# A change to a kernel

A Trainium2 kernel in Tile. Each change is traced through the code before it is run; then its result is given, and at the end why.

## The inputs

From the reference program:

~~~python
D_MODEL = 1024
BATCH = 1
SEQ = 256
DEPTH = 2
N_MEM = 256
HEAD_DIM = 64
ROPE_THETA = 500000.0
ROPE_FRACTION = 4
RMS_EPS = 1e-6
NEG_INF = -1e30
TINY = 1e-20
DSA_HEADS = 8
DSA_IDX_HEADS = 8
DSA_IDX_DIM = 32
DSA_TOPK = 256
DSA_QBLOCK = 128
MOBA_HEADS = 8
MOBA_BLOCK = 256
MOBA_TOPK = 3
MOBA_QBLOCK = 32
NSA_HEADS = 16
NSA_GROUPS = 4
NSA_CMP_LEN = 32
NSA_CMP_STRIDE = 16
NSA_SEL_LEN = 64
NSA_SEL_TOPK = 16
NSA_WINDOW = 512
NSA_QBLOCK = 32
NSA_FORCE = 1e4
MEM_HEADS = 4
MEM_HEAD_DIM = 128
D_FF = ((8 * D_MODEL + 3 * 256 - 1) // (3 * 256)) * 256
AB_SIZES = (DSA_HEADS * HEAD_DIM, HEAD_DIM, HEAD_DIM, DSA_IDX_HEADS * DSA_IDX_DIM, DSA_IDX_DIM, DSA_IDX_HEADS, MOBA_HEADS * HEAD_DIM, MOBA_HEADS * HEAD_DIM, MOBA_HEADS * HEAD_DIM)
AB_WIDTH = sum(AB_SIZES)
AB_MIX_WIDTH = (DSA_HEADS + MOBA_HEADS) * HEAD_DIM
C_SIZES = (NSA_HEADS * HEAD_DIM,) + (NSA_GROUPS * HEAD_DIM,) * 6 + (NSA_HEADS * 3,)
C_WIDTH = sum(C_SIZES)
C_MIX_WIDTH = NSA_HEADS * HEAD_DIM
def setup_inputs(seed=0):
    out = dict(first_inputs(seed))
    for name, value in second_inputs(seed + 1).items():
        if name != "x":
            out[name + "_2"] = value
    return out
def setup_inputs(seed=0):
    import zlib
    import numpy as np
    out = dict(_drawn_inputs(seed))
    spreads = {}
    factors = {'norm_mem': 8.0,
     'norm_mem_src': 8.0,
     'dsa_q_norm': 8.0,
     'dsa_k_norm': 8.0,
     'moba_q_norm': 8.0,
     'moba_k_norm': 6.549,
     'nsa_q_norm': 8.0,
     'nsa_kcmp_norm': 8.0,
     'nsa_ksel_norm': 8.0,
     'nsa_kwin_norm': 8.0,
     'nsa_cmp_pos_k': 8.0,
     'mem_q_norm': 8.0,
     'mem_k_norm': 8.0,
     'norm1_g_2': 3.481,
     'pool_scale_2': 8.0,
     'conv_b_2': 14.545,
     'rg_b_r_2': 44.74,
     'rg_b_i_2': 64.0,
     'norm2_g_2': 12.571,
     'router_group_b_2': 28.091,
     'router_expert_b_2': 44.747,
     'norm_f_g_2': 8.164}
    for name, (base, spread) in spreads.items():
        noise = np.random.default_rng([zlib.crc32(name.encode()), seed]).standard_normal(out[name].shape)
        drawn = base * np.exp(spread * noise) if base else spread * noise
        out[name] = jnp.asarray(drawn.astype(out[name].dtype))
    for name, factor in factors.items():
        out[name] = (out[name] * factor).astype(out[name].dtype)
    return out
~~~

## The kernel

This version passes the check below. Parts that the changes do not touch are left out, as marked.

~~~python
import numpy as np
from contextlib import ExitStack
import concourse.bass as bass
import concourse.tile as tile
from concourse import mybir
FT = mybir.dt.float32
FR = mybir.dt.float32r
BF = mybir.dt.bfloat16
I32 = mybir.dt.int32
AF = mybir.ActivationFunctionType
OP = mybir.AluOpType
AX = mybir.AxisListType
S = 256
D = 1024
KT = 8
EPS = 1e-6
NEG = -1e30
SENT = -3e38
# ... lines 19 to 33 left out
    def __init__(self, t):
        self.t = t
    def __getitem__(self, ix):
        p, k, c = ix
        h = self.t[0].shape[1]
        return self.t[k // h][p, k % h, c]
# ... lines 40 to 46 stand in the diff
        self.tc, self.a, self.out, self.plan, self.stop = tc, a, out, plan, stop
        self.nc = tc.nc
        self.dry = plan is None
        self.order = []
        self.n_get = 0
        self.n_dma = 0
        self.n_split = 0
        self.free = 0
# ... lines 55 to 60 left out
        if not self.dry:
            self.first_raw = next((j for j, (_, sp) in enumerate(plan) if not sp), len(plan))
    def wsrc(self, key):
        name, idx, r0, nk, c0, nc_ = key
        w = self.a[name]
        for i in idx:
            w = w[i]
        return w[r0:r0 + nk * 128, c0:c0 + nc_].rearrange("(k p) n -> p k n", p=128)
    def _dma(self, j):
        key = self.plan[j][0]
        nk, n = key[3], key[5]
        pool = self.raw if self.n0 is None or (j - self.n0) % (self.RAW + self.RAW2) >= self.RAW2 else self.raw2
        t = pool.tile([128, nk, n], FT, tag="raw", name=f"raw{j}")
        self.nc.sync.dma_start(t, self.wsrc(key))
        self.rawt[j] = t
    def _split(self, j, half):
# ... lines 77 to 81 left out
        nk, n = key[3], key[5]
        h = nk // 2
        raw = self.rawt[j][:, half * h:(half + 1) * h, :]
# ... lines 85 to 87 left out
        self.nc.vector.tensor_tensor(lo, raw, hi, op=OP.subtract)
# ... lines 89 to 94 left out
    def wget(self, name, idx, r0, nk, c0, n, split=True):
        key = (name, tuple(idx), r0, nk, c0, n)
        if self.dry:
            self.order.append((key, split))
            return (NULL, NULL) if split else NULL
        i = self.n_get
        assert self.plan[i] == (key, split), (i, self.plan[i], key)
        self.n_get += 1
        self.free = max(self.free, i - 1)
        self.prefetch(2 * i + 1 + self.AHEAD)
        return self.spl.pop(i)
# ... lines 106 to 128 left out
        self.raw2 = pool
# ... lines 130 to 166 left out
    def run(self, gen):
        for c in gen:
            self.tick(c)
    def bank(self, name="b"):
        return self.ps.tile([128, 512], FT, tag="b", name=name)
    def mm(self, out, lhsT, rhs, start, stop):
        self.nc.tensor.matmul(out, lhsT, rhs, start=start, stop=stop, skip_group_check=True)
    def mm3(self, out, xh, xl, wh, wl, start, stop):
        self.mm(out, xh, wh, start, False)
        self.mm(out, xh, wl, False, False)
        self.mm(out, xl, wh, False, stop)
    def bcast_load(self, dst, src_row, n):
        self.nc.sync.dma_start(dst, bass.AP(tensor=src_row.tensor, offset=src_row.offset, ap=[[0, 128], [1, n]])
                                 if not self.dry else NULL)
    def small_load(self, dst, src):
        self.nc.sync.dma_start(dst, src)
    def rstd(self, dst, ss, width, n):
# ... lines 184 to 198 stand in the diff
                V.tensor_tensor(o[:, hs], xf[t][:, hs], gain[:, hs], op=OP.mult)
            for h in range(2):
                hs = slice(512 * h, 512 * h + 512)
                V.tensor_scalar(o[:, hs], o[:, hs], rs[:, t:t + 1], None, op0=OP.mult)
            xs.append(o)
        return xs
    def split_T(self, xs, name, mid=None, dst=None):
        nc = self.nc
        if dst:
            hi, lo = dst
        else:
            hi = self.xt.tile([128, KT, S], FR, tag="xth", name=name + "h")
            lo = self.xt.tile([128, KT, S], FR, tag="xtl", name=name + "l")
        for t in range(2):
            for h in range(2):
                b = self.bank("xT")
                for k in range(4):
                    kk = h * 4 + k
                    nc.tensor.transpose(b[:, k * 128:(k + 1) * 128], xs[t][:, kk * 128:(kk + 1) * 128], self.ident)
                bv = b.rearrange("p (k n) -> p k n", k=4)
                dh = hi[:, 4 * h:4 * h + 4, t * 128:(t + 1) * 128]
                nc.scalar.activation(dh, bv, AF.Copy)
                nc.vector.tensor_tensor(lo[:, 4 * h:4 * h + 4, t * 128:(t + 1) * 128], bv, dh, op=OP.subtract)
            if t == 0 and mid:
                mid((hi, lo))
        return hi, lo
    def proj_x(self, xT, name, idx, c0, n, epi, nk=4):
        hi, lo = xT
        banks = [self.bank("pj0"), self.bank("pj1")]
        for c in range(KT // nk):
            wh, wl = self.wget(name, idx, c * nk * 128, nk, c0, n)
            for t in range(2):
                ts_ = slice(t * 128, (t + 1) * 128)
                for k in range(nk):
                    kk = c * nk + k
# ... lines 234 to 237 left out
    def first_proj(self, xs, hname, name, idx, c0, n, epi):
        w = [self.wget(name, idx, c * 512, 4, c0, n) for c in range(2)]
        def one(xT, t):
            ts_ = slice(t * 128, (t + 1) * 128)
# ... lines 242 to 247 left out
        xT = self.split_T(xs, hname, lambda xT: one(xT, 0))
        one(xT, 1)
        return xT
    def new_y(self):
        return [[self.bank("y"), self.bank("y")], [self.bank("y"), self.bank("y")]]
    def outp(self, y, xh, xl, name, idx, r0, nk, start, stop, ts=(0, 1), hold=None):
        if hold:
            wh, wl = hold[0]
        else:
            wh, wl = self.wget(name, idx, r0, nk, 0, D)
            if hold is not None:
                hold.append((wh, wl))
        for t in ts:
            ts_ = slice(t * 128, (t + 1) * 128)
            for h in range(2):
                hs = slice(h * 512, (h + 1) * 512)
                for k in range(nk):
                    self.mm3(y[t][h], xh(k)[:, ts_], xl(k)[:, ts_], wh[:, k, hs], wl[:, k, hs],
                             start and k == 0, stop and k == nk - 1)
                    yield 3 * 512 / 2400.0
# ... lines 268 to 275 left out
    def head_norm(self, srcs, nh, dh, gain, dst):
        nc = self.nc
        ss = self.sm.tile([128, 2, 16], FT, tag="hss", name="hss", bufs=2)
        n = nh * dh
        hv = lambda a: a.rearrange("p (h d) -> p h d", h=nh)
        for t in range(len(srcs)):
            scr = self.wk.tile([128, 512], FT, tag="hsc", name="hsc", bufs=1)
# ... lines 283 to 320 left out
    def fr(self, b):
        return b if self.dry else b.bitcast(FR)
# ... lines 323 to 353 left out
    def consts(self):
        nc, a, cp, V = self.nc, self.a, self.cp, self.nc.vector
        self.x = cp.tile([128, 2, D + 1], FT, name="x")
        self.xr = [self.x[:, t, :] for t in range(2)]
        nc.sync.dma_start(self.x[:, 0, :D], a["x"][0][0:128, :])
        self.g0 = self.gain_row("norm_mix", 0)
        nc.sync.dma_start(self.x[:, 1, :D], a["x"][0][128:256, :])
        pi_ = cp.tile([128, 2], I32, name="pi_")
        nc.scalar.dma_start(pi_, a["positions"].rearrange("b (t p) -> p (b t)", p=128))
        hp = self.hp = cp.tile([128, 1024], FT, name="hp")
        src = a["head_gains"]
        nc.scalar.dma_start(hp, bass.AP(tensor=src.tensor, offset=src.offset, ap=[[0, 128], [1, 1024]]) if not self.dry else NULL)
        self.preload()
        V.memset(self.x[:, :, D:], 0.032)
        self.mhalf = cp.tile([128, 16], FT, name="mhalf")
        V.memset(self.mhalf, -0.5)
        jp = self.jp = cp.tile([128, 128], I32, name="jp")
        nc.gpsimd.iota(jp, pattern=[[1, 128]], base=0, channel_multiplier=-1)
        self.ident = cp.tile([128, 128], FT, name="ident")
        V.tensor_scalar(self.ident, jp, 0.0, None, op0=OP.is_equal)
        self.identb = cp.tile([128, 128], BF, name="identb")
        V.tensor_scalar(self.identb, jp, 0.0, None, op0=OP.is_equal)
        self.identr = cp.tile([128, 128], FR, name="identr")
        V.tensor_copy(self.identr, self.ident)
        self.diag01 = cp.tile([128, 128], FT, name="diag01")
        V.tensor_scalar(self.diag01, jp, 0.0, None, op0=OP.is_le)
        self.caus1 = cp.tile([128, 256], FT, name="caus1")
        V.memset(self.caus1[:, :128], 0.0)
        self.diagf = self.caus1[:, 128:]
        V.tensor_scalar(self.diagf, jp, 0.0, NEG, op0=OP.is_gt, op1=OP.mult)
        self.diagb = cp.tile([128, 128], BF, name="diagb")
        V.tensor_copy(self.diagb, self.diagf)
# ... lines 386 to 392 stand in the diff
          "nsa_ksel_norm", "nsa_kwin_norm")
    def hgain(self, n):
        i = self.HG.index(n)
        return self.hp[:, 64 * i:64 * i + 64]
    TS = {"ks": "ka", "kw": "kb", "qn": "qa"}
    def tables(self, which):
        V, cp = self.nc.vector, self.tp
        cs, sn = self.cs, self.sn
        def tab(name, g, o=0, hf=8):
            C = cp.tile([128, 2, 2 * hf], FT, tag=f"rC{self.TS.get(name, name)}", name=f"rC{name}")
            Sg = cp.tile([128, 2, 2 * hf], FT, tag=f"rS{self.TS.get(name, name)}", name=f"rS{name}")
            gb = lambda c: g[:, None, c:c + hf].to_broadcast([128, 2, hf])
            c_, s_ = cs[:, :, o:o + hf], sn[:, :, o:o + hf]
            if g is None:
# ... lines 407 to 415 left out
            self.rt[name] = (C, Sg)
        def kgain(name, q, k, keep=16):
            g = cp.tile([128, 64], FT, tag=f"g{self.TS.get(name, name)}", name=f"g{name}")
            V.scalar_tensor_tensor(g, self.hgain(k), 0.125, self.hgain(q), op0=OP.mult, op1=OP.mult)
            if keep:
                V.memset(g[:, :keep], 1.0)
                k8 = cp.tile([128, 16], FT, tag="k8", name=f"k8{name}")
# ... lines 423 to 439 left out
        g = self.gp.tile([128, D], FT, tag="gain", name="gain")
        self.bcast_load(g, src, D)
        return g
    def rope_base(self, pi_):
        nc, cp, V = self.nc, self.cp, self.nc.vector
        NF = 12
# ... lines 446 to 448 left out
        fr = cp.tile([128, NF], FT, name="fr")
# ... lines 450 to 459 left out
        V.tensor_scalar(k, k, MAGIC, None, op0=OP.subtract)
# ... lines 461 to 470 left out
        V.tensor_tensor(k, k, r, op=OP.min)
# ... lines 472 to 497 left out
    def mixer_ab(self):
        nc, at = self.nc, self.at
        xs = self.norm_tok(self.xr, self.g0)
# ... lines 501 to 525 left out
        xT = self.first_proj(xs, "h0", "ab_w_in", (0,), 512, 424, epi_idx)
# ... lines 527 to 532 left out
                tmp = self.wk.tile([128, D + 1], FT, tag="xs", name="qktmp", bufs=3)[:, :D].rearrange("p (t n) -> p t n", t=2)
# ... lines 534 to 559 left out
        for t in (1, 0):
            N = 256 if t else 128
# ... lines 562 to 566 left out
                rl = self.wk.tile([128, D + 1], FT, tag="scr", name="rl", bufs=1)
# ... lines 568 to 575 left out
        for r in range(8):
            for t in range(2):
                m8 = mx[:, 2 * r + t, :]
# ... lines 579 to 590 left out
        class Unit:
# ... lines 592 to 594 left out
            def s(u):
# ... lines 596 to 615 left out
                u.nm = K.sm.tile([128, 2], FT, tag="nm", name="nm", bufs=4)
                u.sm = K.sm.tile([128, 2], FT, tag="se", name="se", bufs=4)
# ... lines 618 to 636 left out
            def c(u):
# ... lines 638 to 641 left out
                for k in range(2):
                    for w in (u0[0], u):
                        es = slice(64 * w.e, 64 * w.e + 64)
# ... lines 645 to 667 left out
    def mixer_nsa(self):
        nc, at, K, F, done = self.nc, self.at, self, self.fillers, self.done
        self.tables("nsa")
        xs = self.norm_tok(self.xr, self.gain_row("norm_mix", 1))
# ... lines 672 to 678 left out
        nc.gpsimd.iota(ip, pattern=[[-128, 2], [0, 2], [16, 15]], base=31, channel_multiplier=-1)
        nc.vector.tensor_scalar(cmpb, ip, 0.0, NEG, op0=OP.is_gt, op1=OP.mult)
# ... lines 681 to 692 left out
        def cmp_gen(j):
            s = "kv"[j]
            if True:
                wd = [self.wk.tile([128, D + 1], FT, tag="xs", name="w1d", bufs=3)[:, :D].rearrange("p (l e) -> p l e", e=64)
                      for _ in range(2)]
# ... lines 698 to 709 left out
                xg = self.wk.tile([128, D + 1], FT, tag="scr", name="xg", bufs=1)[:, :960].rearrange("p (l g n) -> p l g n", l=32, g=2)
                for q in range(2):
                    src = cs[:, :, 16 * q:16 * q + 240].rearrange("p g (n l) -> p g n l", l=16)
                    dst = xg[:, 16 * q:16 * q + 16].rearrange("p l g n -> p g n l")
# ... lines 714 to 786 left out
                tmp = self.wk.tile([128, D + 1], FT, tag="xs", name="nqt", bufs=3)[:, :D].rearrange("p (t n) -> p t n", t=2)
# ... lines 788 to 806 left out
        xT = self.first_proj(xs, "h1", "nsa_w_in", (0,), 0, 512, q0_epi)
        xh, xl = xT
# ... lines 809 to 855 left out
        class Unit:
# ... lines 857 to 859 left out
            def s(u):
# ... lines 861 to 863 left out
                N = 256 if t else 128
# ... lines 865 to 871 left out
                u.nm = K.sm.tile([128, 2], FT, tag="nm", name="nm", bufs=4)
# ... lines 873 to 884 left out
                    PTs[u.h] = K.wk.tile([128, D + 1], FT, tag="xs", name="PT", bufs=3)[:, :768].rearrange("p (r n) -> p r n", r=2)
# ... lines 886 to 899 left out
            def c(u):
# ... lines 901 to 907 left out
                es = [slice(0, 64), slice(64, 128)]
# ... lines 909 to 947 left out
        V = self.nc.vector
        ms = []
        for t in range(2):
            m = self.wk.tile([128, D + 1], FT, tag="xs", name="memx", bufs=3)
# ... lines 952 to 955 left out
    def mem_kv(self, i):
        nc, mp, V = self.nc, self.mp, self.nc.vector
# ... lines 958 to 964 left out
        def piece(c):
            wh, wl = self.wget("mem_w_kv", (i,), 0, 8, 256 * c, 256)
            b = self.bank("kv")
            for t in range(2):
                ts_ = slice(t * 128, (t + 1) * 128)
# ... lines 970 to 973 left out
            bs = [b[:, t * 256:(t + 1) * 256] for t in range(2)]
# ... lines 975 to 990 left out
    def mem_attn(self, i):
        nc, at, K = self.nc, self.at, self
        xs = self.norm_tok(self.xr, self.gain_row("norm_mem", i))
# ... lines 994 to 1011 left out
        hold = [[], []]
        class Unit:
            def __init__(u, h, t):
                u.h, u.t = h, t
            def s(u):
# ... lines 1017 to 1020 left out
                u.nm = K.sm.tile([128, 2], FT, tag="nm", name="nm", bufs=4)
                u.sm = K.sm.tile([128, 2], FT, tag="se", name="se", bufs=4)
# ... lines 1023 to 1035 left out
            def c(u):
                ts_ = slice(u.t * 128, (u.t + 1) * 128)
# ... lines 1038 to 1052 left out
    def ffn(self, i):
        nc, at = self.nc, self.at
        g = self.gain_row("norm_ffn", i)
        xs = self.norm_tok(self.xr, g)
        xh, xl = self.split_T(xs, "hf")
# ... lines 1058 to 1060 left out
        for j in range(NG):
            if True:
                bs = [self.bank("gu"), self.bank("gu")]
# ... lines 1064 to 1080 left out
            if j == NG - 1:
                two = (prev, cur)
                hold = [[], []]
# ... lines 1084 to 1093 left out
    def block2(self):
        nc, at, wk = self.nc, self.at, self.wk
        xs = self.norm_tok(self.xr, self.gain_row("norm1_g_2", 0))
# ... lines 1097 to 1100 left out
        rw = at.tile([128, 2, 8, 64], FT, name="rw")
# ... lines 1102 to 1105 left out
        V = nc.vector
        V.tensor_scalar(s0, lam, -1.0, None, op0=OP.mult)
        V.tensor_tensor(s1, s0, lam, op=OP.min)
        nc.scalar.activation(s1, s1, AF.Exp)
        V.tensor_scalar(s2, s1, 2.0, None, op0=OP.add)
        V.reciprocal(s2, s2)
        V.tensor_tensor(s1, s1, s2, op=OP.mult)
        V.tensor_tensor(s2, s1, s1, op=OP.mult)
# ... lines 1114 to 1117 left out
        V.tensor_tensor(s3, s3, s1, op=OP.mult)
        V.tensor_scalar(s0, s0, 0.0, None, op0=OP.max)
        V.scalar_tensor_tensor(s0, s3, 2.0, s0, op0=OP.mult, op1=OP.add)
        V.tensor_scalar(s1, s0, 8.0, None, op0=OP.mult)
# ... lines 1122 to 1124 left out
        nc.gpsimd.iota(ic, pattern=[[0, 4], [1, 16]], base=1, channel_multiplier=0, allow_small_or_imprecise_dtypes=True)
# ... lines 1126 to 1128 left out
        xh, xl = self.split_T(xs, "hz")
        def wst(name, c0, nk, epi, mh=None, ml=None, per=2):
# ... lines 1131 to 1154 left out
        def gates(c):
            for m in (2 * c, 2 * c + 1):
                b = self.bank("rg")
                for j in range(2):
                    for e in range(2):
                        es = slice(64 * e, 64 * e + 64)
# ... lines 1161 to 1173 left out
        u = w4(wk.tile([128, D + 1], FT, tag="xs", name="pu", bufs=3))
# ... lines 1175 to 1184 left out
        V.tensor_tensor(flat(i_), flat(i_), flat(xc), op=OP.mult)
        V.tensor_tensor(flat(a2), flat(r_), flat(r_), op=OP.mult)
        V.scalar_tensor_tensor(flat(T_), flat(a2), 1.0, flat(T_), op0=OP.add, op1=OP.mult)
        nc.scalar.activation(flat(T_), flat(T_), AF.Sqrt)
        V.tensor_tensor(flat(T_), flat(T_), flat(i_), op=OP.mult)
# ... lines 1190 to 1192 left out
        A = w4(wk.tile([128, D + 1], FT, tag="xs", name="pA", bufs=3))
        B = w4(wk.tile([128, D + 1], FT, tag="scr", name="pB", bufs=1))
# ... lines 1195 to 1208 left out
        def pool_mm():
            for g in range(4):
# ... lines 1211 to 1215 left out
                nc.scalar.activation(yah[:, g, :], t, AF.Copy)
                V.tensor_tensor(yal[:, g, :], t, yah[:, g, :], op=OP.subtract)
        def act_evac(dst, fn):
            def mk(c):
                def epi(q, b):
                    nc.scalar.activation(dst[:, 2 * c:2 * c + 2, :], v2(b), fn)
# ... lines 1222 to 1229 left out
        V.tensor_tensor(flat(hs), flat(hs), flat(gate), op=OP.mult)
        nc.scalar.activation(flat(yh), flat(hs), AF.Copy)
        V.tensor_tensor(flat(yl), flat(hs), flat(yh), op=OP.subtract)
# ... lines 1233 to 1241 left out
        mg = at.tile([128, 8, S], FT, tag="T", name="mg")
        for c in range(2):
            def epi(q, b, c=c):
                o = slice(4 * c + 2 * q, 4 * c + 2 * q + 2)
                V.tensor_tensor(mg[:, o, :], ga[:, o, :], v2(b), op=OP.mult)
            wst("proj_a_2", 512 * c, 4, epi, yah, yal, per=4)
# ... lines 1248 to 1255 stand in the diff
                    V.tensor_tensor(t, gb[:, o, :], v2(b), op=OP.mult)
                    V.tensor_tensor(mg[:, o, :], mg[:, o, :], t, op=OP.add)
# ... lines 1258 to 1385 stand in the diff
                b = self.bank("xg")
                for kk in range(2):
                    k = 2 * k2 + kk
# ... lines 1389 to 1395 stand in the diff
                if k2 % 2:
                    V.tensor_copy(xg[:, 2 * k2:2 * k2 + 2, :], ov)
# ... lines 1398 to 1413 stand in the diff
                    w = [self.wget(nm, (0, e0 + e), 512 * c, 4, 0, 512, split=False) for e in range(2)]
                    for k in range(4):
                        for e in range(2):
                            self.mm(o[es[e], :], xg[:, 4 * c + k, sl[e]], w[e][:, k, :], c == 0 and k == 0, c == 1 and k == 3)
            hg = mo.tile([128, 512], FT, tag="hg", name="hg", bufs=2)
# ... lines 1419 to 1458 stand in the diff
        rv = nc.values_load(cnti[0:1, 0:1], min_val=0, max_val=S)
# ... lines 1460 to 1478 stand in the diff
                        w = ow().rearrange("p (k n) -> p k n", k=2)
                        nc.sync.dma_start(w, self.wsrc((nm, (0, e), 256 * c, 2, 0, 512)))
                        for k in range(2):
# ... lines 1482 to 1508 stand in the diff
        P = lambda name, **k: tc.tile_pool(name=name, **k)
        with ExitStack() as ctx:
            E = ctx.enter_context
            self.cp = E(P("cp", bufs=1))
            self.sm = E(P("sm", bufs=2))
            self.gp = E(P("gp", bufs=1))
# ... lines 1515 to 1518 left out
            if not self.front(P):
                for t in range(2):
                    self.nc.sync.dma_start(self.out[0][t * 128:(t + 1) * 128, :], self.x[:, t, :D])
                return
            with P("mo", bufs=1, reuse_waits="tile") as self.at, P("raw2", bufs=self.RAW2, reuse_waits="tile") as raw2:
                self.open_raw2(raw2)
                self.moe()
    def front(self, P):
        with P("wk", bufs=2) as self.wk, P("xt", bufs=2) as self.xt, P("split", bufs=self.NSPLIT) as self.split:
# ... lines 1528 to 1545 left out
            with P("at", bufs=1) as self.at:
                self.block2()
                self.g2 = self.gain_row("norm2_g_2", 0)
# ... lines 1549 to 1551 left out
def body(tc, a, out, stop=None):
# ... lines 1553 to 1558 left out
_INS = ['x', 'mem', 'positions', 'norm_mix', 'norm_mem', 'norm_mem_src', 'norm_ffn', 'ab_w_in', 'ab_w_out',
        'nsa_w_in', 'nsa_w_out', 'mem_w_q', 'mem_w_kv', 'mem_w_o', 'ffn_w_in', 'ffn_w_out', 'norm1_g_2', 'w_in_2',
        'proj_a_2', 'proj_b_2', 'w_out_2', 'norm2_g_2', 'exp_w_gate_2', 'exp_w_up_2', 'exp_w_down_2', 'norm_f_g_2']
def layout(inputs):
    I = {k: np.asarray(v) for k, v in inputs.items()}
    out = {n: np.ascontiguousarray(I[n]) for n in _INS}
    out["head_gains"] = np.concatenate([I[n].reshape(-1) for n in Kern.HG + ("mem_q_norm", "mem_k_norm")])
    out["cmp_w1"] = np.ascontiguousarray(np.stack(
        [I[f"nsa_cmp_w1_{s}"][0].reshape(32, 64, 64).transpose(1, 0, 2) for s in "kv"]))
    out["cmp_w2"] = np.ascontiguousarray(np.stack([I[f"nsa_cmp_w2_{s}"][0] for s in "kv"], axis=1))
    out["cmp_pos"] = np.ascontiguousarray(np.stack([I[f"nsa_cmp_pos_{s}"][0].T for s in "kv"], axis=1))
    rows = [I["conv_w_2"][0, j] for j in range(4)] + [I[n][0] for n in ("conv_b_2", "rg_b_r_2", "rg_b_i_2", "rg_lambda_2")]
    rows.append(np.concatenate([I["pool_scale_2"][0]] * 2))
    out["chan_params"] = np.ascontiguousarray(np.stack(rows).reshape(9, 8, 128).transpose(2, 0, 1))
    out["pool_w_t"] = np.ascontiguousarray(I["pool_w_2"][0].transpose(1, 0, 2))
    rg = np.stack([I["rg_w_r_2"][0], I["rg_w_i_2"][0]]).reshape(2, 8, 2, 64, 64)
# ... lines 1575 to 1581 stand in the diff
    from concourse.bass_utils import run_bass_kernel_spmd as _run
    nc = _bacc.Bacc("TRN2", target_bir_lowering=False, num_devices=1)
    arrays, args = {}, {}
    for name, arr in layout(inputs).items():
        arrays[f"in_{name}_dram"] = arr
        args[name] = nc.dram_tensor(f"in_{name}_dram", arr.shape, mybir.dt.from_np(arr.dtype),
                                    kind="ExternalInput").ap()
    out = nc.dram_tensor("out_0_dram", (1, S, D), FT, kind="ExternalOutput").ap()
# ... lines 1590 to 1593 left out
~~~

## The check

Each version is built for the chip and then run in the instruction-level simulator with its race detector on. The run must end, and the outputs must be finite and agree with the reference within bounds. A version can fail by a data race, a semaphore race, a deadlock, NaN or inf, wrong values, a read of memory that it has not written, or a refusal by the build. The simulator fills memory that was never written with NaN and refuses most reads of bytes that still belong to an earlier tile. Tile gives a tile its slot at its first write; tiles of one tag take their slots in the order in which the code first writes them, while other ready work may be reordered; a deadlock over slots is found when the kernel is built.

## Change 1, to the kernel above

~~~diff
--- before.py
+++ after.py
@@ -40,7 +40,7 @@
 class Kern:
     MANUAL = ()
     RAW = 3
-    RAW2 = 9
+    RAW2 = 11
     AHEAD = 2
     NSPLIT = 4
     def __init__(self, tc, a, out, plan, stop=None):
@@ -184,15 +184,15 @@
         nc = self.nc
         nc.gpsimd.tensor_scalar(dst, ss, 1.0 / width, EPS, op0=OP.mult, op1=OP.add)
         nc.gpsimd.tensor_tensor(dst, dst, self.mhalf[:, :n], op=OP.pow)
-    def norm_tok(self, xf, gain, outs=None):
+    def norm_tok(self, xf, gain, outs=None, scr=None):
         nc, V = self.nc, self.nc.vector
         ss = self.sm.tile([128, 2], FT, tag="nss", name="nss", bufs=2)
         rs = self.sm.tile([128, 2], FT, tag="nrs", name="nrs", bufs=2)
         xs = []
         for t in range(2):
             o = outs[t] if outs else self.wk.tile([128, D + 1], FT, tag="xs", name="xs", bufs=3)
-            scr = self.wk.tile([128, D + 1], FT, tag="scr", name="scr", bufs=1)
-            nc.scalar.activation(scr, xf[t], AF.Square, scale=1.0 / 32, accum_out=ss[:, t:t + 1])
+            junk = scr if scr else self.wk.tile([128, D + 1], FT, tag="scr", name="scr", bufs=1)
+            nc.scalar.activation(junk, xf[t], AF.Square, scale=1.0 / 32, accum_out=ss[:, t:t + 1])
             nc.gpsimd.tensor_tensor(rs[:, t:t + 1], ss[:, t:t + 1], self.mhalf[:, :1], op=OP.pow)
             for h in range(2):
                 hs = slice(512 * h, 512 * h + 512)
@@ -386,7 +386,8 @@
         self.rope_base(pi_)
         self.tables("ab")
         self.rwt = cp.tile([128, KT, 20], FT, name="rwt")
-        self.rb = cp.tile([20, 1], FT, name="rb")
+        self.rb = cp.tile([1, 20], FT, name="rb")
+        self.warm = cp.tile([128, 1], FT, name="warm")
         nc.sync.dma_start(self.rwt, a["router_w"])
         nc.sync.dma_start(self.rb, a["router_b"])
     HG = ("dsa_q_norm", "dsa_k_norm", "moba_q_norm", "moba_k_norm", "nsa_q_norm", "nsa_kcmp_norm",
@@ -1248,8 +1249,12 @@
         mh = self.xt.tile([128, 8, S], FR, tag="xth", name="mgh")
         ml = self.xt.tile([128, 8, S], FR, tag="xtl", name="mgl")
         y = None
-        for c in range(5):
-            if c < 4:
+        hold = [[], []]
+        def out2(q, ts=(0, 1), hold=None):
+            self.run(self.outp(y, lambda k: mh[:, 2 * q + k, :], lambda k: ml[:, 2 * q + k, :],
+                               "w_out_2", (0,), 256 * q, 2, q == 0, q == 3, ts, hold))
+        for c in range(4):
+            if True:
                 def epi(q, b, c=c):
                     o = slice(2 * c, 2 * c + 2)
                     t = at.tile([128, 2, S], FT, tag="gt", name="gt", bufs=1)
@@ -1258,128 +1263,89 @@
                     nc.scalar.activation(mh[:, o, :], mg[:, o, :], AF.Copy)
                     V.tensor_tensor(ml[:, o, :], mg[:, o, :], mh[:, o, :], op=OP.subtract)
                 wst("proj_b_2", 256 * c, 8, epi, yh, yl)
-            if c >= 1:
-                q = c - 1
-                if y is None:
-                    y = self.new_y()
-                self.run(self.outp(y, lambda k: mh[:, 2 * q + k, :], lambda k: ml[:, 2 * q + k, :],
-                                   "w_out_2", (0,), 256 * q, 2, q == 0, q == 3))
+            if c == 1:
+                y = self.new_y()
+            if 1 <= c < 3:
+                out2(c - 1)
+        for t in range(2):
+            for q in (2, 3):
+                out2(q, (t,), hold[q - 2])
         self.resid(y)
+        nc.scalar.activation(self.warm, ml[:, 7, 0:1], AF.Exp, scale=0.0)
     CAP = 64
     def moe(self):
         nc, mo, V = self.nc, self.at, self.nc.vector
-        self.wk = mo
-        two = lambda tag: [mo.tile([128, D], FT, tag=tag, name=tag, bufs=2) for _ in range(2)]
-        xs = self.norm_tok(self.xr, self.g2, two("ywl"))
+        g4 = self.g4 = lambda name, dt=FT: mo.tile([128, D + 1], dt, tag="g4", name=name, bufs=4)
+        xs = self.norm_tok(self.xr, self.g2, [g4("xs0"), g4("xs1")], g4("junk"))
         h2h = mo.tile([128, 2, D], FR, name="h2h")
         h2l = mo.tile([128, 2, D], FR, name="h2l")
-        rwh = mo.tile([128, KT, 20], FR, name="rwh")
-        rwl = mo.tile([128, KT, 20], FR, name="rwl")
-        rwt, rb = self.rwt, self.rb
-        nc.scalar.activation(rwh, rwt, AF.Copy)
-        V.tensor_tensor(rwl, rwt, rwh, op=OP.subtract)
+        rw = mo.tile([128, KT, 40], FR, name="rw")
+        nc.scalar.activation(rw[:, :, 0:20], self.rwt, AF.Copy)
+        V.tensor_tensor(rw[:, :, 20:40], self.rwt, rw[:, :, 0:20], op=OP.subtract)
+        one = mo.tile([1, 128], FT, name="one")
+        V.memset(one, 1.0)
         jt = mo.tile([128, 128], BF, name="jt")
-        V.tensor_scalar(jt, self.jp, 0.0, None, op0=OP.is_gt)
+        V.tensor_scalar(jt, self.jp, 0.0, None, op0=OP.is_ge)
         onesb = mo.tile([128, 128], BF, name="onesb")
         V.memset(onesb, 1.0)
         io = mo.tile([128, 64], FT, name="io")
-        nc.gpsimd.iota(io, pattern=[[1, 64]], base=0, channel_multiplier=0, allow_small_or_imprecise_dtypes=True)
+        nc.gpsimd.iota(io, pattern=[[1, 64]], base=1, channel_multiplier=0, allow_small_or_imprecise_dtypes=True)
         c4 = mo.tile([128, 4], FT, name="c4")
         nc.gpsimd.iota(c4, pattern=[[-1, 4]], base=4, channel_multiplier=0, allow_small_or_imprecise_dtypes=True)
-        xh, xl = self.split_T(xs, "h2", dst=[mo.tile([128, KT, S], FR, tag="xg", name="h2T", bufs=2) for _ in range(2)])
-        for t in range(2):
-            nc.scalar.activation(h2h[:, t, :], xs[t], AF.Copy)
-            V.tensor_tensor(h2l[:, t, :], xs[t], h2h[:, t, :], op=OP.subtract)
-        b = self.bank("rt")
-        for k in range(KT):
-            self.mm3(b[:20, :256], rwh[:, k, :], rwl[:, k, :], xh[:, k, :], xl[:, k, :], k == 0, k == KT - 1)
-        lgT = mo.tile([20, S], FT, name="lgT")
-        nc.scalar.activation(lgT, b[:20, :256], AF.Identity, bias=rb)
-        b = self.bank("rt2")
-        for t in range(2):
-            nc.tensor.transpose(b[:, t * 20:(t + 1) * 20], lgT[:, t * 128:(t + 1) * 128], self.ident[:20, :20])
-        lg = mo.tile([128, 2, 20], FT, name="lg")
-        V.tensor_copy(lg, b[:, :40].rearrange("p (t n) -> p t n", t=2))
         sm = lambda n, *s: mo.tile([128, *s], FT, name=n)
-        gm, Z, rz = sm("gm", 2), sm("Z", 2), sm("rz", 2)
-        ge, oh = sm("ge", 2, 4), sm("oh", 2, 4)
+        wkr, r8 = sm("wkr", 2, 24), sm("r8", 2, 8)
+        V.memset(wkr[:, :, 16:], -2e38)
+        V.memset(r8, -2e38)
+        lb = self.bank("rt")
+        lv = lb[:, :80].rearrange("p (t n) -> p t n", t=2)
+        def logits(xT, t):
+            ts_ = slice(t * 128, (t + 1) * 128)
+            self.mm(lv[:, t, 0:20], one, self.rb, t == 0, False)
+            for k in range(KT):
+                self.mm(lv[:, t, :], xT[0][:, k, ts_], rw[:, k, :], False, False)
+                self.mm(lv[:, t, 0:20], xT[1][:, k, ts_], rw[:, k, 0:20], False, k == KT - 1)
+            nc.scalar.activation(h2h[:, t, :], xs[t][:, :D], AF.Copy)
+            V.tensor_tensor(h2l[:, t, :], xs[t][:, :D], h2h[:, t, :], op=OP.subtract)
+        xT = self.split_T(xs, "h2", lambda xT: logits(xT, 0),
+                          [mo.tile([128, KT, S], FR, tag="xg", name="h2T", bufs=2) for _ in range(2)])
+        logits(xT, 1)
+        lg = sm("lg", 2, 20)
+        V.tensor_copy(lg, lv[:, :, 20:40])
+        V.tensor_tensor(lg, lg, lv[:, :, 0:20], op=OP.add)
+        gm, gx, Z, rz = sm("gm", 2), sm("gx", 2), sm("Z", 2), sm("rz", 2)
+        ge, oh, pen = sm("ge", 2, 4), sm("oh", 2, 4), sm("pen", 2, 4)
         bc4 = lambda a: a[:, :, None].to_broadcast([128, 2, 4])
         V.tensor_reduce(gm, lg[:, :, 0:4], axis=AX.X, op=OP.max)
         V.tensor_tensor(ge, lg[:, :, 0:4], bc4(gm), op=OP.subtract)
         nc.scalar.activation(ge, ge, AF.Exp)
-        V.tensor_reduce(Z, ge, axis=AX.X, op=OP.add)
-        V.reciprocal(rz, Z)
-        V.tensor_scalar(oh, ge, 1.0, None, op0=OP.is_equal)
-        V.tensor_tensor(oh, oh, c4[:, None, :].to_broadcast([128, 2, 4]), op=OP.mult)
-        V.tensor_reduce(gm, oh, axis=AX.X, op=OP.max)
-        V.tensor_tensor(oh, oh, bc4(gm), op=OP.is_equal)
-        V.tensor_scalar(oh, oh, -1.0, -NEG, op0=OP.add, op1=OP.mult)
-        wkr = sm("wkr", 2, 24)
-        V.memset(wkr[:, :, 16:], -2e38)
-        V.tensor_tensor(wkr[:, :, 0:16].rearrange("p t (g e) -> p t g e", g=4),
-                        lg[:, :, 4:20].rearrange("p t (g e) -> p t g e", g=4),
-                        oh[:, :, :, None].to_broadcast([128, 2, 4, 4]), op=OP.add)
-        m8, r8 = sm("m8", 2, 8), sm("r8", 2, 8)
-        V.memset(r8, -2e38)
-        A, ex, comb = sm("A", 2, 24), sm("ex", 2, 16), sm("comb", 2, 16)
+        V.scalar_tensor_tensor(oh, ge, 1.0, c4[:, None, :].to_broadcast([128, 2, 4]), op0=OP.is_equal, op1=OP.mult)
+        V.tensor_reduce(gx, oh, axis=AX.X, op=OP.max)
+        V.tensor_tensor(pen, oh, bc4(gx), op=OP.is_lt)
+        V.scalar_tensor_tensor(wkr[:, :, 0:16].rearrange("p t (g e) -> p t g e", g=4),
+                               pen[:, :, :, None].to_broadcast([128, 2, 4, 4]), NEG,
+                               lg[:, :, 4:20].rearrange("p t (g e) -> p t g e", g=4), op0=OP.mult, op1=OP.add)
+        m8 = sm("m8", 2, 8)
+        rp, ex, comb = sm("rp", 2, 24), sm("ex", 2, 16), sm("comb", 2, 16)
+        A = mo.tile([128, 2, 16], BF, name="A")
         for t in range(2):
             V.max(out=m8[:, t, :], in_=wkr[:, t, :])
         V.tensor_copy(r8[:, :, 0:2], m8[:, :, 0:2])
         for t in range(2):
-            V.match_replace(out=A[:, t, :], in_to_replace=r8[:, t, :], in_values=wkr[:, t, :], imm_value=SENT)
-        V.tensor_scalar(A, A, SENT, None, op0=OP.is_equal)
-        A16 = A[:, :, 0:16]
-        V.tensor_tensor(ex, wkr[:, :, 0:16], m8[:, :, 0:1].to_broadcast([128, 2, 16]), op=OP.subtract)
-        nc.scalar.activation(ex, ex, AF.Exp)
-        V.tensor_tensor(ex, ex, A16, op=OP.mult)
-        V.tensor_reduce(Z, ex, axis=AX.X, op=OP.add)
-        V.reciprocal(Z, Z)
-        V.tensor_tensor(Z, Z, rz, op=OP.mult)
-        V.tensor_tensor(comb, ex, Z[:, :, None].to_broadcast([128, 2, 16]), op=OP.mult)
-        Ab = mo.tile([128, 2, 16], BF, name="Ab")
-        V.tensor_copy(Ab, A16)
+            V.match_replace(out=rp[:, t, :], in_to_replace=r8[:, t, :], in_values=wkr[:, t, :], imm_value=SENT)
+        V.tensor_scalar(A, rp[:, :, 0:16], SENT, None, op0=OP.is_equal)
         b = self.bank("pos")
-        self.mm(b[:, 0:16], jt, Ab[:, 0, :], True, True)
-        self.mm(b[:, 16:32], onesb, Ab[:, 0, :], False, False)
-        self.mm(b[:, 16:32], jt, Ab[:, 1, :], False, True)
-        self.mm(b[:, 32:48], onesb, Ab[:, 0, :], False, False)
-        self.mm(b[:, 32:48], onesb, Ab[:, 1, :], False, True)
-        posm = sm("posm", 2, 16)
-        V.scalar_tensor_tensor(posm, b[:, :32].rearrange("p (t n) -> p t n", t=2), 1.0, A16, op0=OP.add, op1=OP.mult)
-        V.tensor_scalar(posm, posm, -1.0, None, op0=OP.add)
-        cnt = sm("cnt", 1)
-        V.tensor_reduce(cnt, b[:, 32:48], axis=AX.X, op=OP.max)
-        cnti = mo.tile([128, 1], I32, name="cnti")
-        V.tensor_copy(cnti, cnt)
-        Dm = mo.tile([128, 2, 16, 64], FR, name="Dm")
-        for t in range(2):
-            V.tensor_tensor(Dm[:, t], io[:, None, :].to_broadcast([128, 16, 64]),
-                            posm[:, t, :, None].to_broadcast([128, 16, 64]), op=OP.is_equal)
-        DT = mo.tile([128, 8, S], FR, name="DT")
-        cmh = mo.tile([128, 2, 16], FR, name="cmh")
-        cml = mo.tile([128, 2, 16], FR, name="cml")
-        V.tensor_copy(cmh, comb)
-        V.tensor_tensor(cml, comb, cmh, op=OP.subtract)
-        pair = lambda t, p: Dm[:, t, 2 * p:2 * p + 2, :].rearrange("p e s -> p (e s)")
-        cwS = sm("cwS", 8)
-        def dispatch_T():
-            for q in range(4):
-                b = self.bank("dT")
-                br = b.bitcast(FR) if not self.dry else b
-                for p in range(2):
-                    for t in range(2):
-                        c = p * 256 + t * 128
-                        nc.tensor.transpose(br[:, c:c + 128], pair(t, 2 * q + p), self.identr)
-                nc.scalar.activation(DT[:, 2 * q:2 * q + 2, :], b.rearrange("p (k n) -> p k n", k=2), AF.Copy)
-            b = self.bank("cw")
-            for p in range(8):
-                o = b[:, p * 16:(p + 1) * 16]
-                for t in range(2):
-                    self.mm(o, pair(t, p), cmh[:, t, :], p == 0 and t == 0, False)
-                    self.mm(o, pair(t, p), cml[:, t, :], False, t == 1)
-            V.tensor_copy(cwS[0:64, :], b[0:64, 0:127:18])
-            V.tensor_copy(cwS[64:128, :], b[64:128, 1:128:18])
-        xgs = {}
+        self.mm(b[:, 0:16], jt, A[:, 0, :], True, True)
+        self.mm(b[:, 16:32], onesb, A[:, 0, :], False, False)
+        self.mm(b[:, 16:32], jt, A[:, 1, :], False, True)
+        self.mm(b[:, 32:48], onesb, A[:, 0, :], False, False)
+        self.mm(b[:, 32:48], onesb, A[:, 1, :], False, True)
+        pos = sm("pos", 2, 16)
+        V.tensor_tensor(pos, b[:, :32].rearrange("p (t n) -> p t n", t=2), A, op=OP.mult)
+        Ds, xgs = {}, {}
+        def one_hot(q):
+            d = Ds[q] = mo.tile([128, 2, 4, 64], FR, tag="Dm", name="Dm", bufs=2)
+            V.tensor_tensor(d, io[:, None, None, :].to_broadcast([128, 2, 4, 64]),
+                            pos[:, :, 4 * q:4 * q + 4, None].to_broadcast([128, 2, 4, 64]), op=OP.is_equal)
         def gather(q):
             xg = mo.tile([128, KT, 256], FT, tag="xg", name="xg", bufs=2)
             for k2 in range(4):
@@ -1389,7 +1355,7 @@
                     ks = slice(k * 128, (k + 1) * 128)
                     o = b[:, kk * 256:(kk + 1) * 256]
                     for t in range(2):
-                        d = Dm[:, t, 4 * q:4 * q + 4, :].rearrange("p e s -> p (e s)")
+                        d = Ds[q][:, t].rearrange("p e s -> p (e s)")
                         self.mm(o, h2h[:, t, ks], d, t == 0, False)
                         self.mm(o, h2l[:, t, ks], d, False, t == 1)
                 ov = b.rearrange("p (k n) -> p k n", k=2)
@@ -1398,16 +1364,46 @@
                 else:
                     nc.scalar.activation(xg[:, 2 * k2:2 * k2 + 2, :], ov, AF.Copy)
             xgs[q] = xg
+        one_hot(0)
         gather(0)
-        self.overflow(h2h, h2l, comb, posm, cnti)
-        dispatch_T()
+        V.tensor_reduce(Z, ge, axis=AX.X, op=OP.add)
+        V.reciprocal(rz, Z)
+        V.tensor_tensor(ex, wkr[:, :, 0:16], m8[:, :, 0:1].to_broadcast([128, 2, 16]), op=OP.subtract)
+        nc.scalar.activation(ex, ex, AF.Exp)
+        V.tensor_tensor(ex, ex, A, op=OP.mult)
+        V.tensor_reduce(Z, ex, axis=AX.X, op=OP.add)
+        V.reciprocal(Z, Z)
+        V.tensor_tensor(Z, Z, rz, op=OP.mult)
+        V.tensor_tensor(comb, ex, Z[:, :, None].to_broadcast([128, 2, 16]), op=OP.mult)
+        cm = mo.tile([128, 2, 2, 16], FR, name="cm")
+        V.tensor_copy(cm[:, 0], comb)
+        V.tensor_tensor(cm[:, 1], comb, cm[:, 0], op=OP.subtract)
+        cnt = sm("cnt", 1)
+        V.tensor_reduce(cnt, b[:, 32:48], axis=AX.X, op=OP.max)
+        cnti = mo.tile([128, 1], I32, name="cnti")
+        V.tensor_copy(cnti, cnt)
+        cwS = sm("cwS", 8)
+        def back(p):
+            d = lambda t: Ds[p // 2][:, t, 2 * (p % 2):2 * (p % 2) + 2, :].rearrange("p e s -> p (e s)")
+            b = self.bank("dT")
+            for t in range(2):
+                nc.tensor.transpose(self.fr(b)[:, t * 128:(t + 1) * 128], d(t), self.identr)
+            DT = mo.tile([128, S], FR, tag="DT", name="DT", bufs=2)
+            nc.scalar.activation(DT, b[:, :256], AF.Copy)
+            b = self.bank("cw")
+            for t in range(2):
+                for j in range(2):
+                    self.mm(b[:, 0:2], d(t), cm[:, j, t, 2 * p:2 * p + 2], t == 0 and j == 0, t == 1 and j == 1)
+            V.tensor_copy(cwS[0:64, p:p + 1], b[0:64, 0:1])
+            V.tensor_copy(cwS[64:128, p:p + 1], b[64:128, 1:2])
+            return DT
         y = self.new_y()
+        es = [slice(0, 64), slice(64, 128)]
         for p in range(8):
             e0, q = 2 * p, p // 2
             xg = xgs[q]
             o0 = (p % 2) * 128
             sl = [slice(o0, o0 + 64), slice(o0 + 64, o0 + 128)]
-            es = [slice(0, 64), slice(64, 128)]
             gb, ub = self.bank("g"), self.bank("u")
             for nm, o in (("exp_w_gate_2", gb), ("exp_w_up_2", ub)):
                 for c in range(2):
@@ -1419,40 +1415,43 @@
             nc.scalar.activation(hg, gb, AF.Silu)
             V.tensor_tensor(hg, hg, ub, op=OP.mult)
             if p % 2 == 0 and q < 3:
+                one_hot(q + 1)
                 gather(q + 1)
+            DT = back(p)
             tb = self.bank("hT")
             for k in range(4):
                 nc.tensor.transpose(tb[:, k * 128:(k + 1) * 128], hg[:, k * 128:(k + 1) * 128], self.ident)
             hT = mo.tile([128, 4, 128], FT, tag="hT", name="hT", bufs=2)
             V.tensor_copy(hT, tb.rearrange("p (k n) -> p k n", k=4))
             yb = [self.bank("yd"), self.bank("yd")]
-            for c in range(2):
-                w = [self.wget("exp_w_down_2", (0, e0 + e), 256 * c, 2, 0, D, split=False) for e in range(2)]
-                for k in range(2):
+            nk = 1 if p == 7 else 2
+            for c in range(4 // nk):
+                w = [self.wget("exp_w_down_2", (0, e0 + e), 128 * nk * c, nk, 0, D, split=False) for e in range(2)]
+                for k in range(nk):
+                    kk = nk * c + k
                     for h in range(2):
                         for e in range(2):
-                            self.mm(yb[h][es[e], :], hT[:, 2 * c + k, es[e]], w[e][:, k, h * 512:(h + 1) * 512],
-                                    c == 0 and k == 0, c == 1 and k == 1)
-            yw = mo.tile([128, D], FT, tag="yw", name="yw", bufs=1)
-            ywh = mo.tile([128, D], FR, tag="ywh", name="ywh", bufs=2)
-            ywl = mo.tile([128, D], FR, tag="ywl", name="ywl", bufs=2)
+                            self.mm(yb[h][es[e], :], hT[:, kk, es[e]], w[e][:, k, h * 512:(h + 1) * 512], kk == 0, kk == 3)
+            yw, ywh, ywl = g4("yw"), g4("ywh", FR), g4("ywl", FR)
             for h in range(2):
                 hs = slice(h * 512, (h + 1) * 512)
                 nc.scalar.activation(yw[:, hs], yb[h], AF.Copy, scale=cwS[:, p:p + 1])
                 V.tensor_copy(ywh[:, hs], yw[:, hs])
                 V.tensor_tensor(ywl[:, hs], yw[:, hs], ywh[:, hs], op=OP.subtract)
             for t in range(2):
-                d = DT[:, p, t * 128:(t + 1) * 128]
+                d = DT[:, t * 128:(t + 1) * 128]
                 for h in range(2):
                     hs = slice(h * 512, (h + 1) * 512)
                     self.mm(y[t][h], d, ywh[:, hs], p == 0, False)
                     self.mm(y[t][h], d, ywl[:, hs], False, p == 7)
+            if p == 1:
+                self.overflow(h2h, h2l, comb, pos, cnti)
         self.resid(y)
         g = self.gain_row("norm_f_g_2")
-        xs = self.norm_tok(self.xr, g, two("ywl"))
+        xs = self.norm_tok(self.xr, g, [g4("xs0"), g4("xs1")], g4("junk"))
         for t in range(2):
-            nc.sync.dma_start(self.out[0][t * 128:(t + 1) * 128, :], xs[t])
-    def overflow(self, h2h, h2l, comb, posm, cnti):
+            nc.sync.dma_start(self.out[0][t * 128:(t + 1) * 128, :], xs[t][:, :D])
+    def overflow(self, h2h, h2l, comb, pos, cnti):
         nc, tc, V = self.nc, self.tc, self.nc.vector
         if self.dry:
             return
@@ -1460,19 +1459,19 @@
         mo = self.at
         with tc.If(rv > self.CAP):
             cov = mo.tile([128, 2, 16], FT, name="cov")
-            V.scalar_tensor_tensor(cov, posm, float(self.CAP), comb, op0=OP.is_ge, op1=OP.mult)
+            V.scalar_tensor_tensor(cov, pos, float(self.CAP), comb, op0=OP.is_gt, op1=OP.mult)
             xf = mo.tile([128, KT, S], FT, tag="xg", name="oxf", bufs=2)
             for t in range(2):
-                x = mo.tile([128, D], FT, tag="yw", name="oh2", bufs=1)
+                x = self.g4("oh2")[:, :D]
                 V.tensor_tensor(x, h2h[:, t, :], h2l[:, t, :], op=OP.add)
                 for h in range(2):
                     b = self.bank("oT")
                     for k in range(4):
                         nc.tensor.transpose(b[:, k * 128:(k + 1) * 128], x[:, h * 512 + k * 128:h * 512 + (k + 1) * 128], self.ident)
                     V.tensor_copy(xf[:, 4 * h:4 * h + 4, t * 128:(t + 1) * 128], b.rearrange("p (k n) -> p k n", k=4))
-            ow = lambda: mo.tile([128, D], FT, tag="ywl", name="ow", bufs=2)
+            ow = lambda: self.g4("ow")[:, :D]
             for e in range(16):
-                res = []
+                hg = [mo.tile([128, 512], FT, tag="hg", name="ohg", bufs=2) for _ in range(2)]
                 for nm in ("exp_w_gate_2", "exp_w_up_2"):
                     bs = [self.bank("og"), self.bank("og")]
                     for c in range(4):
@@ -1482,27 +1481,29 @@
                             for t in range(2):
                                 self.mm(bs[t], xf[:, 2 * c + k, t * 128:(t + 1) * 128], w[:, k, :],
                                         c == 0 and k == 0, c == 3 and k == 1)
-                    res.append(bs)
-                hT = mo.tile([128, 2, 512], FT, tag="ywh", name="ohT", bufs=2)
+                    for t in range(2):
+                        if nm == "exp_w_gate_2":
+                            nc.scalar.activation(hg[t], bs[t], AF.Silu)
+                        else:
+                            V.tensor_tensor(hg[t], hg[t], bs[t], op=OP.mult)
+                hT = self.g4("ohT")[:, :D].rearrange("p (t n) -> p t n", t=2)
                 for t in range(2):
-                    hg = mo.tile([128, 512], FT, tag="hg", name="ohg", bufs=2)
-                    nc.scalar.activation(hg, res[0][t], AF.Silu)
-                    V.tensor_tensor(hg, hg, res[1][t], op=OP.mult)
                     b = self.bank("oT")
                     for k in range(4):
-                        nc.tensor.transpose(b[:, k * 128:(k + 1) * 128], hg[:, k * 128:(k + 1) * 128], self.ident)
+                        nc.tensor.transpose(b[:, k * 128:(k + 1) * 128], hg[t][:, k * 128:(k + 1) * 128], self.ident)
                     V.tensor_copy(hT[:, t, :], b)
-                ys = self.new_y()
-                for c in range(4):
-                    w = ow()
-                    nc.sync.dma_start(w, self.wsrc(("exp_w_down_2", (0, e), 128 * c, 1, 0, D))[:, 0, :])
+                for h in range(2):
+                    ys = [self.bank("oy"), self.bank("oy")]
+                    for c in range(2):
+                        w = ow().rearrange("p (k n) -> p k n", k=2)
+                        nc.sync.dma_start(w, self.wsrc(("exp_w_down_2", (0, e), 256 * c, 2, 512 * h, 512)))
+                        for k in range(2):
+                            kk = 2 * c + k
+                            for t in range(2):
+                                self.mm(ys[t], hT[:, t, kk * 128:(kk + 1) * 128], w[:, k, :], kk == 0, kk == 3)
                     for t in range(2):
-                        for h in range(2):
-                            self.mm(ys[t][h], hT[:, t, c * 128:(c + 1) * 128], w[:, h * 512:(h + 1) * 512], c == 0, c == 3)
-                for t in range(2):
-                    for h in range(2):
                         xv = self.x[:, t, h * 512:(h + 1) * 512]
-                        V.scalar_tensor_tensor(xv, ys[t][h], cov[:, t, e:e + 1], xv, op0=OP.mult, op1=OP.add)
+                        V.scalar_tensor_tensor(xv, ys[t], cov[:, t, e:e + 1], xv, op0=OP.mult, op1=OP.add)
     def emit(self):
         tc = self.tc
         self.done = set()
@@ -1575,7 +1576,7 @@
     out["rg_w_t"] = np.ascontiguousarray(rg.transpose(2, 3, 0, 1, 4).reshape(128, 2, 8, 64))
     rwt = np.concatenate([I["router_group_w_2"][0], I["router_expert_w_2"][0]], axis=1)
     out["router_w"] = np.ascontiguousarray(rwt.reshape(8, 128, 20).transpose(1, 0, 2))
-    out["router_b"] = np.concatenate([I["router_group_b_2"][0], I["router_expert_b_2"][0]])[:, None].copy()
+    out["router_b"] = np.concatenate([I["router_group_b_2"][0], I["router_expert_b_2"][0]])[None].copy()
     return out
 def kernel(**inputs):
     import concourse.bacc as _bacc
~~~

### Trace

1. The hunks in order.
- `RAW2` 9→11: pool raw2 and the ring period.
- `norm_tok` gains `scr`.
- `rb` becomes [1, 20]; new `warm` tile.
- block2: the last two `w_out_2` chunks run token-half first through `hold`; a dummy Exp follows.
- moe head: tag "g4" (4 slots of [128, D+1]) replaces yw/ywh/ywl/scr; `rw` packs hi|lo; logits go straight into bank "rt"; 1-based positions; Dm and DT rotate with 2 bufs.
- moe body: the softmax weights come after `gather(0)`; `back(p)` is per pair; down chunks use nk=1 at p=7; `overflow` moves to after p==1.
- overflow: `is_gt`, g4 tiles, gate activated at once, down split by column half.
- layout: `router_b` becomes [1, 20].

2. Space. raw2 grows by 2 × 4·512·4 = 16384 B. Removed: yw 4096, ywh 8192, ywl 8192, scr about 4100, Dm 8192, DT 8192, lgT 1024. Added: g4 4 × about 4100 = 16400, Dm 4096, DT 2048. Change: +16384 + 22544 − 41988, about −3 KB, and the other small tiles do not turn that around. The moe phase does not grow, and cp gains only a few words.

3. Raw ring. `(j - self.n0) % (self.RAW + self.RAW2) >= self.RAW2`: period 14, residues 0..10 in raw2 (bufs=`self.RAW2`=11), 11..13 in raw (3). Each pool's slots recur every 14 tiles. The prefetch limit is in left-out lines.

4. Does `hold` in block2 keep weights past their slot? c=1 creates y, then out2(0); c=2 out2(1). Then t=0: q=2 and q=3 both wget and append; t=1 reuses `hold[0]`. After q=3's wget no wget comes before t=1 is done. Start falls on q==0 for both t, stop on q==3. All of mh/ml is written by c=3. Sound.

5. `warm`: Exp(0·ml) with ml finite, output [128,1], never read. Harmless.

6. `norm_tok` in moe: first writes in g4 are junk, xs0, xs1. Junk is written again for t=1 on the same ScalarE and is a live tile. Width D+1 matches `xf[t]`, whose last column carries the epsilon. Is `self.wk` still used in moe? The printed users pass `scr` now; resid's body is left out.

7. Logits bank. t=0: the fp32 matmul `one`×`rb` (K=1, M=128, N=20) with start clears the bank's bits and writes cols 0:20. k=0 with N=40 adds to 0:20 and overwrites 20:40, whose bits are clear; the low term adds to 0:20. t=1: cols 40:60 without start find clear bits and overwrite. The Trainium skill's PSUM page allows precisely this: first_mm only on the first matmul in the bank, disjoint columns after. The PE completes matmuls in order. `lg` = hl + (bias+hh+lh). Each VectorE instruction has one PSUM input. Columns 20:40 never get stop; by that same page last_mm has no effect.

8. Does logits(xT, 0) read unwritten halves? It reads `[:, k, 0:128]`, all eight k written by both h of t=0 before `mid`. The xs tiles are read by h2h/h2l after that and only then freed.

9. Group selection. oh = (ge==1)·c4, gx its max, pen = oh<gx: 1 for every group but the first maximum, and pen·NEG + lg matches the old (oh−1)·1e30. The `scalar_tensor_tensor` has three free dims as written; pen folds to [1,8],[0,4], wkr to [24,2],[1,16], lg to [20,2],[1,16]. So even a two-dim encoding would hold each; the Trainium skill does not give this op's limit. A build risk, without a line that makes it fail.

10. Positions. jp = j−p, jt = (j≥p), so the count includes the token itself: members get 1.., and ·A gives 0 for the rest. io starts at 1, so 0 matches nothing and 64 still matches. Overflow `is_gt` 64 equals the old ≥64 on zero-based values. A holds exact 0/1 in bf16. `rp` is only replaced where r8 matches, as before.

11. Is `b` still bank "pos" when cnt reads `b[:, 32:48]`? gather and back assign their own local `b`; moe's b is unchanged between. The bank is then held during gather(0): 1 plus rotating ones. Z is reduced from ge, which nothing overwrites.

12. Dm slots. Ds[0] before the loop; p=0 makes Ds[1] and back(0) reads Ds[0]; p=1 back(1) reads Ds[0]; p=2 makes Ds[2] in Ds[0]'s slot, whose last readers were emitted at p=1. p=4 makes Ds[3] after Ds[1]'s last use at p=3; p=6 and 7 read Ds[3].

13. `back(p)`: d(t) is columns e=2(p%2)..+1, 128 slots. Transposes fill cols 0:256 and DT copies exactly those. The weight matmul has start only at t=j=0, N=2 (fp32r, even), rhs `cm[:, j, t, 2p:2p+2]`; rows 0:64 take col 0, rows 64:128 col 1, which is each expert's own weight. cwS column p is complete before the scaled copy reads it.

14. Down. p<7: nk=2, c=0,1, rows 256c, kk 0..3. p=7: nk=1, c=0..3, rows 128c, kk=c. Start at kk==0, stop at kk==3. The two e halves are in different quadrants, so each start clears its own. The dry plan follows the same branch, so the assert holds.

15. g4 in the loop: yw, ywh, ywl at p=0, then p=1's three against four slots. p=1's ywh waits for p=0 tiles whose readers precede it in program order; no cycle.

16. Overflow after p=1. y occupies four banks. Gate takes 2, Silu frees them, up takes 2; "oT" 1; "oy" 2 per half: within eight if ps has eight, whose size is left out; the replaced form held more beside its output banks. Starts there touch other banks, so y's bits survive.
Tag xg: xgs[0] is finished after p=1, xgs[1] is live; oxf takes the former slot, and gather(2) at p=2 takes it after the If. Tag hg: both ohg fit once hg of p=0,1 are transposed. g4: ohT plus rotating ow. Could a prefetched DMA before the If wait for a reader after it? `free` admits only tiles whose readers were already emitted; the rest of prefetch is unseen.

17. Overflow values. hg[t] is Silu(gate), then times up. Down: rows 256c+128k with columns 512h..+511, hT block kk=2c+k, added into x[:, t, 512h..] with cov. x was consumed by norm_tok earlier, and `resid(y)` adds later; the order of the two additions does not matter. h2h, h2l, comb, pos stay live and unmodified.

18. Tail: junk, xs0, xs1 in g4 after p=7's users; the output DMA takes `[:, :D]`, the norm filled both halves. `rb` [1,20] matches the layout `[None]`.

19. Weighing: no fault is established. What remains is the three-dim `scalar_tensor_tensor` and unseen helpers (prefetch, resid). The riskiest new access is oxf and the g4 tiles inside the If in mid-accumulation, closed by `if p == 1:` standing after all readers of xgs[0]. The forecast is a pass.

Verdict before the run: it passes the check (chance of passing: 77 in 100).

### Result

The version deadlocked.

~~~text
DeadlockException: Deadlock detected!
Tile Dm_13246 (needed by I-13247, InstTensorTensor from kernel.py::1347) is waiting for a slot of tag 'Dm' (without tag= or offset=, a tile's tag is its name) of pool 'mo' (bufs=2); all of that tag's slots are held by Dm_11006, Dm_12973.
Tile oT_11246 (needed by I-11240, BassTileConditionalBlock from kernel.py::1460) is waiting for a slot of tag 'b' of pool 'ps' (bufs=8); only 4 of that tag's slots are held (by y_10953, y_10954, y_10955, y_10956), but this control-flow block can't start until as many are free as its body uses.
Tile raw177_12934 (needed by I-12935, InstDMACopy from kernel.py::74) is waiting for a slot of tag 'raw' of pool 'raw2' (bufs=11); all of that tag's slots are held by raw163_11113, raw167_11137, raw168_11139, raw169_11149, raw170_11151, raw171_11185, raw172_11187, raw173_11197, raw174_11199, raw175_12922, raw176_12924.
Tile raw178_12936 (needed by I-12937, InstDMACopy from kernel.py::74) is waiting for a slot of tag 'raw' of pool 'raw' (bufs=3); all of that tag's slots are held by raw164_11115, raw165_11125, raw166_11127.
If the tiles on a line above must be live at the same time, raise bufs= for their tag or give some of them another tag.
  line 1591, in kernel: with tile.TileContext(nc) as tc:
~~~

## Trying a fix

The block at line 1460 is the `tc.If` of `overflow`. For tag 'b' the message shows eight slots, four held by `y_10953` to `y_10956`, and says that the block cannot start until as many are free as its body uses. Its many "oT", "og" and "oy" tiles evidently ask for more than the remaining four. `if p == 1:` puts the block between the first and last matmuls into `y`, so `y` is released only after p=7 and `resid(y)`, which wait behind the block: a cycle. Dm_13246 and the raw tiles wait for readers queued behind it. Trace step 16 counted banks live at once, not the block's entry demand. The repair needs a call with no accumulator open; just before `new_y`, `cnti` is ready and only that call moves.

~~~diff
--- before.py
+++ after.py
@@ -1398,4 +1398,5 @@
             V.tensor_copy(cwS[64:128, p:p + 1], b[64:128, 1:2])
             return DT
+        self.overflow(h2h, h2l, comb, pos, cnti)
         y = self.new_y()
         es = [slice(0, 64), slice(64, 128)]
@@ -1445,6 +1446,4 @@
                     self.mm(y[t][h], d, ywh[:, hs], p == 0, False)
                     self.mm(y[t][h], d, ywl[:, hs], False, p == 7)
-            if p == 1:
-                self.overflow(h2h, h2l, comb, pos, cnti)
         self.resid(y)
         g = self.gain_row("norm_f_g_2")
~~~

Before `new_y` every earlier bank, "pos" included, has its last reader ahead of the block, so all eight 'b' slots can become free. Tag xg then holds only `xgs[0]`, leaving one slot for `oxf`; the four g4 and two hg slots are free too. No tile is added. The remaining risk is a fault in the loop or in left-out prefetch code that the deadlock hid; the earlier kernel called `overflow` at a similar point, which favours a pass. Chance of passing: 85 in 100.

The patched version passed the check.

The run confirms that the call before `y = self.new_y()` ends the deadlock; the patched version was not run on a chip. The patch cures the fault and gives up the late place of the block behind the first two expert pairs. It does not show how many banks the block asks for, nor that the raw tiles' readers stood behind it: `prefetch` is left out, so that part of the cause is a likely reading.

## Why change 1 failed

A `tc.If` block is scheduled as one unit, so its slots must be free before it starts; the build's message states this rule. The case turns on whether a tile held at that point can be freed only by work that must follow the block. Before the change the call stood ahead of `y = self.new_y()`, so no accumulator was open when the block began.

On a chip. The build stops while the instructions are being ordered, so no program exists and nothing reaches a chip.

The trace in hindsight. Step 16 went wrong. It wrote "Gate takes 2, Silu frees them, up takes 2" and "within eight", which assumes that the block takes slots one by one as ordinary code does. The count to make was the body's use against the slots free on entry.

The printed code had the signs. Per expert the body makes two "og" banks twice, two "oT" and two "oy" twice, ten tiles, so a need of more than the four left beside `y` was likely. The accumulator is made above the loop and read by `self.resid(y)` below it, with the call between. Step 1 had noted the move.

Step 19 named the right place, "inside the If in mid-accumulation", but closed it with `if p == 1:` and the readers of `xgs[0]`, which says nothing of tag "b". Step 17 holds for the values; for the slots it matters that `resid(y)` and the block both add into `self.x`, so the residual add must wait for the block, though the body of `resid` is left out. The printed lines give a second reason: `oxf` comes before the tile of `gather(2)` in tag `xg`, so the matmuls into `y` from p=4 on follow the block too.

To carry over. When a change moves a `tc.If` block, adds tiles to its body or keeps a tile live across it, list the tiles held across the block and check that on entry each tag has as many free slots as the body uses beyond those that its own tiles already hold, which can be more than a count of the tiles that must be live at once. Then check whether what frees the held tiles must itself follow the block.
